# A change to a kernel

A Trainium2 kernel in raw Bass. Each change is traced through the code before it is run; then its result is given, and at the end why.

## The inputs

From the reference program:

~~~python
D_MODEL = 1024
BATCH = 1
SEQ = 256
DEPTH = 2
CHUNK = 64
Q_BLOCK = 2 * CHUNK
N_META = 16
HEAD_DIM = 64
ATT_W = D_MODEL // 2
ATT_HEADS = ATT_W // HEAD_DIM
CONV_W = D_MODEL // 4
CONV_K = 31
POOL_W = D_MODEL // 4
POOL_WINDOWS = (2, 4, 8, 16)
POOL_GROUPS = len(POOL_WINDOWS)
POOL_GROUP_W = POOL_W // POOL_GROUPS
N_BRANCH = 3
IN_W = 3 * ATT_W + ATT_HEADS + 2 * CONV_W + POOL_W + N_BRANCH * D_MODEL
D_FF = ((8 * D_MODEL // 3 + 127) // 128) * 128
N_EXPERTS = 8
TOP_K = 2
D_FF_EXPERT = 7 * D_MODEL // 2
N_DENSE = (DEPTH + 1) // 2
N_MOE = DEPTH // 2
NEG_INF = -1e30
kernel_name = "hybrid_fox_conformer_pool_moe_trunk"
_drawn_inputs = setup_inputs
def setup_inputs(seed: int = 0) -> dict:
    key = jax.random.key(seed)
    ks = iter(jax.random.split(key, 32))
    nrm = lambda shape, s: jax.random.normal(next(ks), shape, jnp.float32) * s
    gain = lambda shape: 1.0 + nrm(shape, 0.02)
    return {
        "x": nrm((BATCH, SEQ, D_MODEL), 1.0),
        "meta": nrm((N_META, D_MODEL), 1.0),
        "norm_mix": gain((DEPTH, D_MODEL)),
        "w_in": nrm((DEPTH, D_MODEL, IN_W), D_MODEL ** -0.5),
        "b_in": nrm((DEPTH, IN_W), 0.02),
        "q_norm": gain((DEPTH, HEAD_DIM)),
        "k_norm": gain((DEPTH, HEAD_DIM)),
        "w_attn_o": nrm((DEPTH, ATT_W, D_MODEL), ATT_W ** -0.5),
        "conv_w": nrm((DEPTH, CONV_K, CONV_W), CONV_K ** -0.5),
        "conv_b": nrm((DEPTH, CONV_W), 0.02),
        "conv_ln_g": gain((DEPTH, CONV_W)),
        "conv_ln_b": nrm((DEPTH, CONV_W), 0.02),
        "w_conv_o": nrm((DEPTH, CONV_W, D_MODEL), CONV_W ** -0.5),
        "pool_w": nrm((DEPTH, POOL_GROUPS, POOL_GROUP_W, POOL_GROUP_W), POOL_GROUP_W ** -0.5),
        "pool_scale": gain((DEPTH, POOL_W)),
        "w_pool_o": nrm((DEPTH, POOL_W, D_MODEL), POOL_W ** -0.5),
        "w_out": nrm((DEPTH, D_MODEL, D_MODEL), D_MODEL ** -0.5),
        "norm_ffn": gain((DEPTH, D_MODEL)),
        "w_ff_gate": nrm((N_DENSE, D_MODEL, D_FF), D_MODEL ** -0.5),
        "w_ff_up": nrm((N_DENSE, D_MODEL, D_FF), D_MODEL ** -0.5),
        "w_ff_down": nrm((N_DENSE, D_FF, D_MODEL), D_FF ** -0.5),
        "w_router": nrm((N_MOE, D_MODEL, N_EXPERTS), D_MODEL ** -0.5),
        "b_router": nrm((N_MOE, N_EXPERTS), 0.01),
        "w_e_gate": nrm((N_MOE, N_EXPERTS, D_MODEL, D_FF_EXPERT), D_MODEL ** -0.5),
        "w_e_up": nrm((N_MOE, N_EXPERTS, D_MODEL, D_FF_EXPERT), D_MODEL ** -0.5),
        "w_e_down": nrm((N_MOE, N_EXPERTS, D_FF_EXPERT, D_MODEL), D_FF_EXPERT ** -0.5),
    }
def setup_inputs(seed=0):
    import zlib
    import numpy as np
    out = dict(_drawn_inputs(seed))
    spreads = {}
    factors = {'q_norm': 4.259,
     'k_norm': 3.847,
     'pool_scale': 2.718,
     'conv_b': 3.209,
     'conv_ln_g': 3.131,
     'conv_ln_b': 4.129,
     'b_router': 2.857}
    for name, (base, spread) in spreads.items():
        noise = np.random.default_rng([zlib.crc32(name.encode()), seed]).standard_normal(out[name].shape)
        drawn = base * np.exp(spread * noise) if base else spread * noise
        out[name] = __import__('jax').numpy.asarray(drawn.astype(out[name].dtype))
    for name, factor in factors.items():
        out[name] = (out[name] * factor).astype(out[name].dtype)
    return out
~~~

## The kernel

This version passes the check below. Parts that the changes do not touch are left out, as marked.

~~~python
from contextlib import ExitStack
import numpy as np
import concourse.bass as bass
from concourse import mybir
# ... lines 5 to 10 stand in the diff
P = 128
BANK = 512
BANKS = 8
def trunk_program(nc, x, meta, norm_mix, w_in, b_in, q_norm, k_norm, w_attn_o, conv_w, conv_b, conv_ln_g,
                  conv_ln_b, w_conv_o, pool_w, pool_scale, w_pool_o, w_out, norm_ffn, w_ff_gate, w_ff_up,
                  w_ff_down, w_router, b_router, w_e_gate, w_e_up, w_e_down, out):
    _, SEQ, D = x.shape
    META = meta.shape[0]
    DEPTH, _, IN_W = w_in.shape
    HD = q_norm.shape[1]
    ATT_W = w_attn_o.shape[1]
    HEADS = ATT_W // HD
    TAPS, CONV_W = conv_w.shape[1:]
    GROUPS, GW = pool_w.shape[1:3]
    POOL_W = GROUPS * GW
    D_FF = w_ff_gate.shape[2]
    EXPERTS, D_FE = w_e_gate.shape[1], w_e_gate.shape[3]
    L = META + SEQ
    assert DEPTH == 2 and SEQ == 2 * P and META == 16 and 2 * HD == P and 2 * GW == P
    KD = D // P
    QT = ATT_W // P
    CT = CONV_W // P
    PT_ = POOL_W // P
    GT = 3 * KD
    FT = D_FF // P
    ET = D_FE // P
# ... lines 37 to 40 left out
    PAD_C = TAPS - 1
    PAD_P = 16
    EPS_RMS, EPS_LN = 1e-6, 1e-5
    NEG = -1e30
# ... lines 45 to 53 stand in the diff
        def cols(w, c0, n):
            return w[:, c0:c0 + n].rearrange("(k p) n -> p k n", p=P), w.shape[0] // P, n
        blocks.append((("conv", l), *cols(w_in[l], COL_CONV, 2 * CONV_W)))
        blocks.append((("pool", l), *cols(w_in[l], COL_POOL, POOL_W)))
        for i, part in enumerate("qkv"):
# ... lines 59 to 66 left out
        if l == 0:
            for i in range(0, FT, 4):
                n = min(4, FT - i) * P
                blocks.append((("ff_gate", i // 4), *cols(w_ff_gate[0], i * P, n)))
                blocks.append((("ff_up", i // 4), *cols(w_ff_up[0], i * P, n)))
            for half in range(2):
                for k in range(0, FT, 8):
# ... lines 74 to 90 stand in the diff
        order.append(("x", kt))
    for l in range(DEPTH):
        order += [("norm", l)] + ([("param", 0), ("param", 1)] if l == 0 else [])
        order += [("conv", l, i) for i in range(2 * CT)] + [("pool", l, i) for i in range(PT_)]
# ... lines 95 to 112 left out
        if l == 0:
            order += [("norm", "ffn")]
            for f in range(FT):
                order += [("ffg", f), ("ffu", f)]
            order += [("ffd", d) for d in range(KD)]
# ... lines 118 to 152 stand in the diff
        vtok = vtok_flat.rearrange("p (j n) -> p j n", j=3)
# ... lines 154 to 178 stand in the diff
        pw = sb("pw", [P, DEPTH, PT_, P])
        wr = sb("wr", [P, KD, EXPERTS])
        wrg = sb("wrg", [P, KD, EXPERTS])
# ... lines 182 to 188 left out
        frow = sb("frow", [HEADS, L])
        qgain = sb("qgain", [P, 2])
# ... lines 191 to 211 stand in the diff
        mx = sb("mx", [P, 2, 8])
        mi = sb("mi", [P, 2, 8], U32)
        mif = sb("mif", [P, 2, 8])
        oh0 = sb("oh0", [P, 2, EXPERTS])
        oh1 = sb("oh1", [P, 2, EXPERTS])
# ... lines 217 to 228 stand in the diff
        zeroed = sem("psum_zeroed")
        pw_zeroed = sem("pool_blocks_zeroed")
# ... lines 231 to 256 left out
        m_ready = sem("mixed_ready")
# ... lines 258 to 266 left out
        routed = sem("routed")
        comb_ready = sem("combine_ready")
# ... lines 269 to 285 stand in the diff
        C_MIX, C_FFN = 0, KD
        C_Q = 2 * KD
        C_K = C_Q + QT
# ... lines 289 to 321 left out
        for half in range(2):
# ... lines 323 to 325 left out
        def wait_used(eng, n):
            name = blocks[n][0]
            if name in down_used_at:
                eng.wait_ge(down_used, down_used_at[name])
# ... lines 330 to 337 stand in the diff
                eng.wait_ge(taken, n - BANKS + 1)
            return psum[n % BANKS]
        def ready_unit(eng, name):
            eng.wait_ge(psum_ready, unit[name] + 1)
            return psum[unit[name] % BANKS]
        def wait_taken(eng, name):
# ... lines 344 to 349 stand in the diff
            return (2, 1, 0) if l == 0 else (2, 1)
        def scored(l, h, n):
            return sum(len(score_tiles(i)) * HEADS for i in range(l)) + len(score_tiles(l)) * h + n
        class Steps:
            def __init__(self, eng, semaphore):
                self.eng, self.semaphore, self.n = eng, semaphore, 0
            def did(self, instruction):
                self.n += 1
                instruction.then_inc(self.semaphore, 1)
                return self.n
            def settle(self, n=None):
                self.eng.wait_ge(self.semaphore, self.n if n is None else n)
        def load_params(eng, l):
# ... lines 363 to 375 left out
            for g in range(GROUPS):
                b = GW * (g % 2)
                eng.dma_start(pw[b:b + GW, l, g // 2, b:b + GW], pool_w[l, g]).then_inc(s_par[l], 16)
        block = ctx.enter_context(nc.Block())
        @block.sync
        def _(sp):
            sp.dma_start(xload, x[0].rearrange("(j p) n -> p j n", p=P)).then_inc(s_x, 16)
            sp.dma_start(mload, meta).then_inc(s_x, 16)
            for n, (name, src, k, cols_) in enumerate(blocks):
                if n >= RING:
                    wait_used(sp, n - RING)
# ... lines 387 to 425 stand in the diff
        @block.gpsimd
        def _(pool):
            steps = Steps(pool, pool_step)
            pool.memset(ident[:, :], 0.0).then_inc(consts, 1)
            pool.memset(ones[:, :], 1.0).then_inc(consts, 1)
            pool.memset(mean_ones[:, :], 1.0 / CONV_W).then_inc(consts, 1)
            pool.memset(tri[:, :, :], 1.0).then_inc(consts, 1)
            pool.memset(upad[:, :, 0:PAD_C], 0.0).then_inc(consts, 1)
            pool.memset(ppad[:, :, 0:PAD_P], 0.0).then_inc(consts, 1)
            pool.iota(iota_i, pattern=[[1, SLOTS]], base=0, channel_multiplier=0).then_inc(consts, 1)
# ... lines 436 to 446 left out
            for l in range(DEPTH):
# ... lines 448 to 460 left out
                for g in range(GROUPS):
                    b, c, w = GW * (g % 2), g // 2, 2 ** (g + 1)
                    total = (psa, psb)[g % 2]
# ... lines 464 to 493 left out
        def _(pe):
# ... lines 495 to 497 left out
            def project(name, w, c0, rhs, kts, t0=0, out_rows=P):
                bank = free_unit(pe, name)
                for kt in range(kts):
                    mm = nc.tensor.matmul(bank[0:out_rows, t0:L], w[:, kt, c0:c0 + P], rhs(kt), start=(kt == 0), stop=(kt == kts - 1))
                mm.then_inc(psum_ready, 1)
            def norm_sum(name, k):
                bank = free_unit(pe, name)
                for kt in range(KD):
                    pe.wait_ge(sq_ready, k * KD + kt + 1)
                    mm = nc.tensor.matmul(bank[:, 0:L], ones[:, :], sq[:, kt, :], start=(kt == 0), stop=(kt == KD - 1))
# ... lines 508 to 511 left out
            for kt in range(KD):
# ... lines 513 to 515 left out
                for j in range(2):
                    tr = nc.tensor.transpose(bank[:, TOK[j + 1][0]:TOK[j + 1][0] + P], xload[:, j, c], ident[:, :])
# ... lines 518 to 523 left out
            for l in range(DEPTH):
# ... lines 525 to 610 left out
                def scores(h):
# ... lines 612 to 615 left out
                    for j in score_tiles(l):
                        a, n = TOK[j]
                        c0, keys = S_COL[j]
                        mm = nc.tensor.matmul(bank[0:n, c0:c0 + keys], qkT[b:b + HD, i, a:a + n], qkT[b:b + HD, QT + i, 0:keys],
# ... lines 620 to 670 left out
                if l == 0:
# ... lines 672 to 680 left out
                    for half in range(2):
                        banks = []
                        for k in range(KB):
# ... lines 684 to 686 left out
                            for d in range(4):
                                if k == 0:
                                    banks.append(free_unit(pe, ("ffd", 4 * half + d)))
                                for kt in range(ks):
# ... lines 691 to 693 left out
                                    mm = nc.tensor.matmul(banks[d][:, 0:L], w[:, kt, d * P:(d + 1) * P], hidden[:, f, :],
# ... lines 695 to 699 left out
            for n in range(4):
                j, half = n // 2, n % 2
                a = TOK[j + 1][0]
                bank = free_unit(pe, ("htok", n))
                for d in range(4):
                    if j == 0:
                        wait_taken(pe, residual(3, 4 * half + d))
                    tr = nc.tensor.transpose(bank[:, d * P:(d + 1) * P], hT[:, 4 * half + d, a:a + P], ident[:, :])
                tr.then_inc(psum_ready, 1)
            bank = free_unit(pe, ("logit",))
            pe.wait_ge(wrg_ready, 1)
            for j in range(2):
                a = TOK[j + 1][0]
                for kt in range(KD):
                    mm = nc.tensor.matmul(bank[:, j * EXPERTS:(j + 1) * EXPERTS], hT[:, kt, a:a + P], wrg[:, kt, :],
                                          start=(kt == 0), stop=(kt == KD - 1))
            mm.then_inc(psum_ready, 1)
# ... lines 717 to 816 stand in the diff
            steps = Steps(act_e, act_step)
            load_params(act_e, 0)
            def root(n):
                wait_taken(act_e, (("norm", 0), ("norm", "ffn"), ("norm", 1))[n])
                a_(rms[:, 0, :], rms[:, 0, :], ACT.Sqrt).then_inc(root_ready, 1)
            def squares(n):
                for kt in range(KD):
                    wait_taken(act_e, residual(n, kt))
                    a_(sq[:, kt, :], hT[:, kt, :], ACT.Square).then_inc(sq_ready, 1)
            for l in range(DEPTH):
# ... lines 827 to 867 left out
                if l == 0:
                    squares(1)
                    root(1)
                    for f in range(FT):
                        bank = ready_unit(act_e, ("ffg", f))
                        if f >= 2:
                            wait_taken(act_e, ("ffu", f - 2))
                        a_(silu[:, f % 2, :], bank[:, 0:L], ACT.Silu).then_inc(silu_ready, 1)
            for j in range(2):
                wait_taken(act_e, ("htok", 2 * j + 1))
                if j > 0:
                    act_e.wait_ge(ss_ready, j)
                a_(tok_sq, hacc[:, j, :], ACT.Square, accum_out=ss[:, j:j + 1]).then_inc(ss_ready, 1)
            act_e.wait_ge(sms_ready, 1)
# ... lines 882 to 896 stand in the diff
            steps = Steps(dve, dve_step)
            freed = [0]
            def frees(name, instruction, count=1):
                assert unit[name] == freed[0], (name, freed[0])
                freed[0] += count
                instruction.then_inc(taken, count)
            v.memset(pw[:, :, :, :].rearrange("p l c n -> p (l c n)"), 0.0).then_inc(pw_zeroed, 1)
            for i in range(BANKS):
                v.memset(psum[i][:, :], 0.0).then_inc(zeroed, 1)
# ... lines 906 to 939 left out
            for l in range(DEPTH):
# ... lines 941 to 948 left out
                last = [0] * CT
# ... lines 950 to 1032 left out
                for h in range(HEADS):
                    bank = ready_unit(dve, ("s", l, h))
                    tiles = score_tiles(l)
# ... lines 1036 to 1052 left out
                    frees(("pt", l, h), v.tensor_copy(pt[:, :], bank[:, 0:3 * P]))
                    bank = ready_unit(dve, ("ptm", l, h))
                    frees(("ptm", l, h), v.tensor_copy(ptm[:, t0:], bank[0:META, t0:L]))
# ... lines 1056 to 1074 left out
            steps.did(v.tensor_tensor(wrg[:, :, :], wr[:, :, :],
                                      par[:, 2 * (DEPTH - 1), C_FFN:C_FFN + KD].unsqueeze(2).broadcast_to([P, KD, EXPERTS]), ALU.mult))
            v.tensor_copy(lg[:, :, :], pos[:, :, 0:8]).then_inc(wrg_ready, 1)
            for n in range(4):
# ... lines 1079 to 1084 stand in the diff
            steps.did(v.reciprocal(srs[:, :], srt[:, :]))
            steps.settle()
            bank = ready_unit(dve, ("logit",))
# ... lines 1088 to 1093 left out
            v.tensor_tensor(gap[:, :], mx[:, :, 1], mx[:, :, 0], ALU.subtract).then_inc(gap_ready, 1)
# ... lines 1095 to 1113 left out
            steps.settle()
            for j in range(2):
                v.scalar_tensor_tensor(comb[:, j, 0:EXPERTS], oh1[:, j, :], pr1[:, j:j + 1], comb[:, j, 0:EXPERTS], ALU.mult, ALU.add)\
# ... lines 1117 to 1163 stand in the diff
def kernel(**inputs):
    import concourse.bacc as bacc
# ... lines 1166 to 1168 left out
    for name in _INS:
        a = np.ascontiguousarray(inputs[name])
        arrays[f"in_{name}"] = a
        args.append(nc.dram_tensor(f"in_{name}", a.shape, mybir.dt.from_np(a.dtype), kind="ExternalInput").ap())
# ... lines 1173 to 1176 left out
~~~

## The check

Each version is built for the chip and then run in the instruction-level simulator with its race detector on. The run must end, and the outputs must be finite and agree with the reference within bounds. A version can fail by a data race, a semaphore race, a deadlock, NaN or inf, wrong values, a read of memory that it has not written, or a refusal by the build. The simulator fills memory that was never written with NaN and refuses most reads of bytes that still belong to an earlier tile. The race detector takes semaphore waits and drains, with what follows from them, as order. Queue order serves between TensorE's matmuls and transposes, except in the row-tile case below; on another engine it does not order a compute instruction's write after an earlier compute instruction's read, whatever the distance. It also counts as data races, when nothing orders them, two engines on one PSUM bank and 32-partition quadrant, reads included; two matmuls from different row tiles of one tiling mode into one bank and quadrant; and two Pool instructions in which different Q7 cores both read or both write the same 16 partitions, the cores being counted from each operand's start partition. A wait on an engine's compute instruction covers its earlier compute instructions. Most reads of SBUF or PSUM bytes last written under another tensor's name are refused, padding included.

## Change 1, to the kernel above

~~~diff
--- before.py
+++ after.py
@@ -5,6 +5,7 @@
 ALU = mybir.AluOpType
 ACT = mybir.ActivationFunctionType
 F32 = mybir.dt.float32
+F32R = mybir.dt.float32r
 I32 = mybir.dt.int32
 U32 = mybir.dt.uint32
 AX_X = mybir.AxisListType.X
@@ -45,9 +46,7 @@
     TOK = [(0, META), (META, P), (META + P, P)]
     S_COL = {2: (0, L), 1: (L, META + P), 0: (L + META + P, META)}
     SW = L + META + P + META
-    WIDTHS = (128, 144, 160, 256)
     SLOTS = SEQ
-    assert WIDTHS[-1] == SLOTS
     BW = 4096
     blocks = []
     for l in range(DEPTH):
@@ -74,17 +73,21 @@
                     n = min(8, FT - k)
                     blocks.append((("ff_down", half, k // 8), *cols(w_ff_down[0][k * P:(k + n) * P, :], half * D // 2, D // 2)))
     RING = 5
-    ERING = 7
     index = {b[0]: n for n, b in enumerate(blocks)}
     NB = len(blocks)
+    HB = BW // 2
+    RAW, SPLIT = 7, 3
     FB = ET // 4
-    EB = 3 * FB
-    assert EB % ERING == 0
-    ESEQ = [("g", 0), ("u", 0)]
-    for i in range(1, FB):
-        ESEQ += [("g", i), ("u", i), ("d", i - 1)]
-    ESEQ.append(("d", FB - 1))
+    ESEQ = []
+    for i in range(FB):
+        ESEQ += [(kind, i, h) for kind in "gu" for h in range(2)]
+        ESEQ += [("d", i - 1, h) for h in range(2)] if i else []
+    ESEQ += [("d", FB - 1, h) for h in range(2)]
+    EB = len(ESEQ)
     epos = {b: n for n, b in enumerate(ESEQ)}
+    assert EB % RAW == 0 and EB % SPLIT == 0
+    MAX_JOBS = EXPERTS + 2 * SEQ // (P + 1)
+    TABLE = MAX_JOBS + 1
     order = []
     GATES_F, GATES_H = 5, GT - 2 * HEADS
     for kt in range(KD):
@@ -118,35 +121,23 @@
     order += [("htok", n) for n in range(4)] + [("logit",), ("pos",)]
     unit = {name: n for n, name in enumerate(order)}
     NU = len(order)
-    U_PG, U_H, U_Y, U_O = 4, 5, 5 + ET, 9 + ET
+    F_PG, F_T, F_O = 2, 3, 3 + FB
+    EF = F_O + 4
+    U_PG, U_H, U_T, U_O = 2, 3, 4, 3 + 2 * FB
     EU = U_O + 4
     ctx = ExitStack()
+    mixers = ExitStack()
     with ctx:
         def sb(name, shape, dt=F32):
             return ctx.enter_context(nc.sbuf_tensor(name, shape, dt))
+        def sbm(name, shape, dt=F32):
+            return mixers.enter_context(nc.sbuf_tensor(name, shape, dt))
         def sem(name):
             return ctx.enter_context(nc.semaphore(name))
         psum = [ctx.enter_context(nc.psum_tensor(f"bank{i}", [P, BANK], F32)) for i in range(BANKS)]
         ring = sb("ring", [P, RING, BW])
-        spare = sb("spare", [P, 2 * BW])
-        gates = spare[:, 0:GT * L].rearrange("p (b d t) -> p b d t", b=3, d=KD)
-        hidden = spare[:, 0:FT * L].rearrange("p (f t) -> p f t", f=FT)
-        xload = spare[:, 0:2 * D].rearrange("p (j n) -> p j n", j=2)
-        mload = spare[0:META, 2 * D:3 * D]
         hT = sb("hT", [P, KD, L])
-        hn = sb("hn", [P, KD, L])
-        qkT = sb("qkT", [P, 2 * QT, L])
-        mT = qkT
         vT = sb("vT", [P, QT, L])
-        fbm = sb("fbm", [P, HEADS, SW])
-        sq = fbm[:, :, 0:L]
-        conv_buf = sb("conv_buf", [P, 4 * CT, L])
-        conv_in = conv_buf[:, 0:2 * CT, :]
-        cy = conv_buf[:, 2 * CT:3 * CT, :]
-        csq = conv_buf[:, 3 * CT:4 * CT, :]
-        upad = sb("upad", [P, CT, PAD_C + L])
-        ppad = sb("ppad", [P, PT_, PAD_P + L])
-        poolo = sb("poolo", [P, PT_, L])
         att_buf = sb("att_buf", [P, QT * L + 3 * ATT_W])
         attT = att_buf[:, 0:QT * L].rearrange("p (i t) -> p i t", i=QT)
         vtok_flat = att_buf[:, QT * L:QT * L + 3 * ATT_W]
@@ -154,25 +145,16 @@
         WP = PT_ * (PAD_P + L)
         psa = vtok_flat[:, 0:WP].rearrange("p (c t) -> p c t", c=PT_)
         psb = vtok_flat[:, WP:2 * WP].rearrange("p (c t) -> p c t", c=PT_)
-        sc = sb("sc", [P, 2, SW])
-        pt = sb("pt", [P, 3 * P])
-        ptm = sb("ptm", [META, L])
-        rms = sb("rms", [P, 2, L])
-        rstd = sb("rstd", [P, 2, L])
-        silu = sb("silu", [P, 2, L])
-        silu_flat = silu[:, :, :].rearrange("p a t -> p (a t)")
         ident = sb("ident", [P, P])
         ones = sb("ones", [P, P])
         mean_ones = sb("mean_ones", [P, P])
         head_ones = sb("head_ones", [P, P])
         tri = sb("tri", [P, 3, L])
         strict = tri[:, 1, META - 1:META - 1 + P]
-        iota_i = rms[:, :, :].rearrange("p a t -> p (a t)")[:, 0:SLOTS].bitcast(I32)
         iota_f = sb("iota_f", [P, SLOTS])
         rcnt = sb("rcnt", [P, PT_, PAD_P])
         NA = 2 * KD + 3 * QT + 2 * CT + PT_ + GT + 3 * CT + PT_ + 2
         NT = TAPS * CT
-        rows = silu_flat[:, 0:2 * DEPTH * P].rearrange("p (r n) -> p r n", n=P)
         par = sb("par", [P, 2 * DEPTH, P])
         bf_bc = sb("bf_bc", [P, DEPTH, HEADS])
         wf = sb("wf", [P, DEPTH, KD, HEADS])
@@ -191,21 +173,8 @@
         nmax = sb("nmax", [P, 2, 3])
         rsum = sb("rsum", [P, 2, 3])
         rinv = sb("rinv", [P, 2, 3])
-        def flat(t):
-            return t[:, :, :].rearrange("p a t -> p (a t)")
-        hacc = att_buf[:, 0:2 * D].rearrange("p (j n) -> p j n", j=2)
-        xs = flat(qkT)[:, 0:2 * D].rearrange("p (j n) -> p j n", j=2)
-        gbc = flat(vT)[:, 0:D]
-        xg = hn[:, :, 0:SLOTS]
-        fbm_flat = flat(fbm)
-        yT = fbm_flat[:, 0:KD * SLOTS].rearrange("p (d s) -> p d s", d=KD)
-        psel = fbm_flat[:, KD * SLOTS:(KD + 2) * SLOTS].rearrange("p (j s) -> p j s", j=2)
-        pgat = fbm_flat[:, (KD + 2) * SLOTS:(KD + 4) * SLOTS].rearrange("p (j s) -> p j s", j=2)
-        ytok = flat(hT)[:, 0:2 * D].rearrange("p (s n) -> p s n", s=2)
-        act = flat(conv_buf)[:, 0:8 * SLOTS].rearrange("p (b f s) -> p b f s", b=2, f=4)
-        pgT = flat(tri)[:, 0:2 * SEQ].rearrange("p (s t) -> p s t", s=2)
-        esilu = silu_flat[:, 0:2 * SLOTS].rearrange("p (b s) -> p b s", b=2)
-        tok_sq = fbm_flat[:, 0:D]
+        job_table = sb("job_table", [P, 2, TABLE], I32)
+        n_jobs = sb("n_jobs", [P, 2], I32)
         small = {n: sb(n, [P, 2]) for n in ("ss", "sms", "srt", "srs", "gap", "pexp", "pden", "pr0", "pr1")}
         ss, sms, srt, srs, gap, pexp, pden, pr0, pr1 = (small[n] for n in small)
         lg = sb("lg", [P, 2, 8])
@@ -217,12 +186,62 @@
         comb = sb("comb", [P, 2, 2 * EXPERTS])
         mask = sb("mask", [P, 2, 2 * EXPERTS])
         pos = sb("pos", [P, 2, 2 * EXPERTS])
-        count = sb("count", [P, EXPERTS], I32)
+        spare = sbm("spare", [P, 2 * BW])
+        gates = spare[:, 0:GT * L].rearrange("p (b d t) -> p b d t", b=3, d=KD)
+        hidden = spare[:, 0:FT * L].rearrange("p (f t) -> p f t", f=FT)
+        xload = spare[:, 0:2 * D].rearrange("p (j n) -> p j n", j=2)
+        mload = spare[0:META, 2 * D:3 * D]
+        hn = sbm("hn", [P, KD, L])
+        qkT = sbm("qkT", [P, 2 * QT, L])
+        mT = qkT
+        fbm = sbm("fbm", [P, HEADS, SW])
+        sq = fbm[:, :, 0:L]
+        conv_buf = sbm("conv_buf", [P, 4 * CT, L])
+        conv_in = conv_buf[:, 0:2 * CT, :]
+        cy = conv_buf[:, 2 * CT:3 * CT, :]
+        csq = conv_buf[:, 3 * CT:4 * CT, :]
+        upad = sbm("upad", [P, CT, PAD_C + L])
+        ppad = sbm("ppad", [P, PT_, PAD_P + L])
+        poolo = sbm("poolo", [P, PT_, L])
+        sc = sbm("sc", [P, 2, SW])
+        pt = sbm("pt", [P, 3 * P])
+        ptm = sbm("ptm", [META, L])
+        rms = sbm("rms", [P, 2, L])
+        rstd = sbm("rstd", [P, 2, L])
+        silu = sbm("silu", [P, 2, L])
+        silu_flat = silu[:, :, :].rearrange("p a t -> p (a t)")
+        iota_i = rms[:, :, :].rearrange("p a t -> p (a t)")[:, 0:SLOTS].bitcast(I32)
+        rows = silu_flat[:, 0:2 * DEPTH * P].rearrange("p (r n) -> p r n", n=P)
+        def flat(t):
+            return t[:, :, :].rearrange("p a t -> p (a t)")
+        hacc = att_buf[:, 0:2 * D].rearrange("p (j n) -> p j n", j=2)
+        gbc = flat(vT)[:, 0:D]
+        raw = flat(ring)[:, 0:RAW * HB].rearrange("p (r n) -> p r n", r=RAW)
+        rest = flat(ring)[:, RAW * HB:RING * BW]
+        xs = rest[:, 0:2 * D].rearrange("p (j n) -> p j n", j=2)
+        hid = rest[:, 2 * D:2 * D + BANK]
+        esilu = rest[:, 2 * D + BANK:2 * D + 3 * BANK].rearrange("p (b n) -> p b n", b=2)
+        ytok = rest[:, 2 * D + 3 * BANK:3 * D + 3 * BANK]
+        psel = rest[:, 3 * D + 3 * BANK:3 * D + 3 * BANK + 2 * P].rearrange("p (j s) -> p j s", j=2)
+        pgat = rest[:, 3 * D + 3 * BANK + 2 * P:3 * D + 3 * BANK + 4 * P].rearrange("p (j s) -> p j s", j=2)
+        tok_sq = ytok
+        pgT = flat(tri)[:, 0:SEQ]
+        mixers.close()
+        cum = sb("cum", [P, 4, 2 * EXPERTS])
+        cmp = sb("cmp", [P, TABLE, EXPERTS])
+        jobf = sb("jobf", [P, 2, TABLE])
+        w_hi = sb("w_hi", [P, SPLIT, HB], F32R)
+        w_lo = sb("w_lo", [P, SPLIT, HB], F32R)
+        xg_hi = sb("xg_hi", [P, D], F32R)
+        xg_lo = sb("xg_lo", [P, D], F32R)
+        act_hi = sb("act_hi", [P, BANK], F32R)
+        act_lo = sb("act_lo", [P, BANK], F32R)
         s_x = sem("x_loaded")
         s_par = [sem(f"params_loaded{l}") for l in range(DEPTH)]
         s_out = sem("out_written")
         s_gbc = sem("ffn_gain_loaded")
-        slot_full = [sem(f"slot_full{i}") for i in range(ERING)]
+        slot_full = [sem(f"slot_full{i}") for i in range(RING)]
+        landed = [sem(f"expert_block_landed{i}") for i in range(RAW)]
         psum_ready = sem("psum_ready")
         taken = sem("units_taken")
         down_used = sem("down_block_used")
@@ -269,17 +288,15 @@
         sel_ready = sem("selection_ready")
         e_full = sem("expert_unit_ready")
         e_taken = sem("expert_units_taken")
-        e_down_used = sem("expert_down_used")
-        e_silu = sem("expert_silu_ready")
-        y_ready = sem("expert_out_ready")
-        yT_ready = sem("expert_out_copied")
+        hi_ready = sem("high_part_ready")
+        lo_ready = sem("low_part_ready")
+        split_used = sem("split_block_used")
+        e_scalar = sem("expert_scalar_step")
         N_PAR = [15 + 4, 15 + 4 + 2]
         def tokens_of(l):
             return 0 if l == 0 else META
-        def eslot(b, k):
-            i = b % ERING
-            flat_slot = ring[:, i, :] if i < RING else spare[:, (i - RING) * BW:(i - RING + 1) * BW]
-            return flat_slot.rearrange("p (k n) -> p k n", k=k)
+        def weight_rows(t, b):
+            return t[:, b % SPLIT, :].rearrange("p (k n) -> p k n", k=2 if ESEQ[b][0] == "d" else 4)
         def block_ap(name):
             _, _, k, n = blocks[index[name]]
             return ring[:, index[name] % RING, 0:k * n].rearrange("p (k n) -> p k n", k=k)
@@ -330,8 +347,6 @@
             else:
                 eng.wait_ge(psum_ready, unit[last_unit[name]] + 1)
         last_in_slot = {s: max(n for n in range(NB) if n % RING == s) for s in range(RING)}
-        used_before = {s: sum(n % RING == s for n in range(NB)) for s in range(RING)}
-        used_before.update({s: 0 for s in range(RING, ERING)})
         def free_unit(eng, name):
             n = unit[name]
             if n >= BANKS:
@@ -344,6 +359,14 @@
             eng.wait_ge(taken, unit[name] + 1)
         def wait_etaken(eng, e, u):
             eng.wait_ge(e_taken, e * EU + (u + 2))
+        def wait_split_used(eng, job, b):
+            eng.wait_ge(split_used, job * EB + (b + 1 + SPLIT))
+        A_X, A_Y = 0, 2 + 2 * FB
+        A_SILU = [2] + [2 * i + 1 for i in range(1, FB)]
+        A_TURN = [2 * i + 4 for i in range(FB - 1)] + [1 + 2 * FB]
+        EA = A_Y + 2
+        def wait_scalar(eng, job, n):
+            eng.wait_ge(e_scalar, job * EA + (n + 1))
         def residual(n, kt):
             return (("x", kt), ("out", 0, kt), ("ffd", kt), ("out", 1, kt))[n]
         def score_tiles(l):
@@ -387,39 +410,34 @@
                 dst = ring[:, n % RING, 0:k * cols_].rearrange("p (k n) -> p k n", k=k)
                 sp.dma_start(dst, src).then_inc(slot_full[n % RING], 16)
             def expert_block(e, b):
-                kind, i = ESEQ[b]
+                kind, i, h = ESEQ[b]
                 if kind == "d":
-                    src = w_e_down[0][bass.ds(e, 1), i * BANK:(i + 1) * BANK, :].rearrange("a (k p) n -> p (a k) n", p=P)
+                    r = (2 * i + h) * 2 * P
+                    src = w_e_down[0][bass.ds(e, 1), r:r + 2 * P, :].rearrange("a (k p) n -> p (a k) n", p=P)
                 else:
-                    w = w_e_gate if kind == "g" else w_e_up
-                    src = w[0][bass.ds(e, 1), :, i * BANK:(i + 1) * BANK].rearrange("a (k p) n -> p (a k) n", p=P)
-                sp.dma_start(eslot(b, 4 if kind == "d" else KD), src).then_inc(slot_full[b % ERING], 16)
-            def wait_expert_block(e, b):
-                kind, i = ESEQ[b]
-                if kind == "d" and i == FB - 1:
-                    sp.wait_ge(y_ready, e * 4 + 4)
-                elif kind == "d":
-                    sp.wait_ge(e_down_used, e * (FB - 1) + (i + 1))
-                else:
-                    sp.wait_ge(e_full, e * EU + (U_H + 4 * i + 4))
-            for b in range(ERING):
-                if b < RING:
-                    wait_used(sp, last_in_slot[b])
-                else:
-                    sp.wait_ge(m_ready, DEPTH * KD)
+                    w, r = (w_e_gate if kind == "g" else w_e_up), h * D // 2
+                    src = w[0][bass.ds(e, 1), r:r + D // 2, i * BANK:(i + 1) * BANK].rearrange("a (k p) n -> p (a k) n", p=P)
+                dst = raw[:, b % RAW, :].rearrange("p (k n) -> p k n", k=2 if kind == "d" else 4)
+                sp.dma_start(dst, src).then_inc(landed[b % RAW], 16)
+            for b in range(RAW):
+                wait_used(sp, last_in_slot[b // 2])
                 expert_block(0, b)
-            with sp.Fori(0, EXPERTS - 1) as e:
-                for b in range(ERING, EB):
-                    wait_expert_block(e, b - ERING)
-                    expert_block(e, b)
-                for b in range(ERING):
-                    wait_expert_block(e, b + EB - ERING)
-                    expert_block(e + 1, b)
-            for b in range(ERING, EB):
-                wait_expert_block(EXPERTS - 1, b - ERING)
+            sp.wait_ge(routed, 3)
+            last = sp.value_load(n_jobs[0:1, 1:2], min_val=EXPERTS - 1, max_val=MAX_JOBS - 1)
+            with sp.Fori(0, last) as job:
+                e_up, e_down = (sp.value_load(job_table[0:1, 0, bass.ds(job, 1)], min_val=0, max_val=EXPERTS - 1) for _ in range(2))
+                for b in range(RAW, EB):
+                    sp.wait_ge(lo_ready, job * EB + (b - RAW + 1))
+                    expert_block(e_down if ESEQ[b][0] == "d" else e_up, b)
+                e1 = sp.value_load(job_table[0:1, 0, bass.ds(job + 1, 1)], min_val=0, max_val=EXPERTS - 1)
+                for b in range(RAW):
+                    sp.wait_ge(lo_ready, job * EB + (b + EB - RAW + 1))
+                    expert_block(e1, b)
+            for b in range(RAW, EB):
+                sp.wait_ge(lo_ready, last * EB + (b - RAW + 1))
                 expert_block(EXPERTS - 1, b)
             for n, (j, half) in enumerate((j, half) for j in range(2) for half in range(2)):
-                wait_etaken(sp, EXPERTS - 1, U_O + n)
+                wait_etaken(sp, last, U_O + n)
                 sp.dma_start(out[0, j * P:(j + 1) * P, half * BANK:(half + 1) * BANK],
                              hacc[:, j, half * BANK:(half + 1) * BANK]).then_inc(s_out, 16)
             sp.wait_ge(s_out, 4 * 16)
@@ -717,100 +735,82 @@
             bank = free_unit(pe, ("pos",))
             pe.wait_ge(mask_ready, 2)
             for c, terms in enumerate((((strict, 0),), ((ones[:, :], 0), (strict, 1)), ((ones[:, :], 0), (ones[:, :], 1)))):
+                if c == 2:
+                    mm.then_inc(split_used, SPLIT)
                 for n, (lhs, j) in enumerate(terms):
                     mm = nc.tensor.matmul(bank[:, c * EXPERTS:(c + 1) * EXPERTS], lhs, mask[:, j, 0:EXPERTS],
                                           start=(n == 0), stop=(n == len(terms) - 1))
             mm.then_inc(psum_ready, 1)
-            pe.wait_ge(routed, 2)
+            pe.wait_ge(routed, 3)
             pe.wait_ge(xs_ready, 1)
             pe.wait_ge(taken, NU)
-            def expert(e, width):
-                def unit_bank(u):
-                    if u < 4:
-                        if u == 0:
-                            wait_etaken(pe, e, -1)
-                    else:
-                        wait_etaken(pe, e, u - 4)
-                    return psum[u % 4]
-                def landed(b):
-                    pe.wait_ge(slot_full[b % ERING], e * (16 * (EB // ERING)) + 16 * (used_before[b % ERING] + b // ERING + 1))
-                pe.wait_ge(sel_ready, e * 4 + 4)
-                for u in range(4):
-                    bank = unit_bank(u)
-                    for d in range(2):
-                        kt = 2 * u + d
+            jobs = pe.value_load(n_jobs[0:1, 0:1], min_val=EXPERTS, max_val=MAX_JOBS)
+            def split_matmuls(bank, terms, w_h, w_l, first, last):
+                n, total = 0, 3 * len(terms)
+                for which in range(2):
+                    for x_h, x_l, k, c in terms:
+                        for lhs in ((x_h, x_l), (x_h,))[which]:
+                            w = (w_h, w_l)[which]
+                            mm = nc.tensor.matmul(bank[:, :], lhs, w[:, k, c:c + BANK], start=(first and n == 0), stop=(last and n == total - 1))
+                            n += 1
+                return mm
+            with pe.Fori(0, jobs) as job:
+                def block_split(b):
+                    pe.wait_ge(lo_ready, job * EB + (b + 1))
+                pe.wait_ge(sel_ready, job * 4 + 4)
+                wait_etaken(pe, job, -1)
+                for u in range(2):
+                    bank = psum[4 + u]
+                    for d in range(4):
+                        kt = 4 * u + d
                         for j in range(2):
-                            mm = nc.tensor.matmul(bank[:, d * SLOTS:d * SLOTS + width], xs[:, j, kt * P:(kt + 1) * P],
-                                                  psel[:, j, 0:width], start=(j == 0), stop=(j == 1))
+                            mm = nc.tensor.matmul(bank[:, d * P:(d + 1) * P], xs[:, j, kt * P:(kt + 1) * P],
+                                                  psel[:, j, :], start=(j == 0), stop=(j == 1))
                     mm.then_inc(e_full, 1)
-                bank = unit_bank(U_PG)
-                tiles = [(s, min(P, width - s * P)) for s in range(-(-width // P))]
-                for s, n in tiles:
-                    for j in range(2):
-                        tr = nc.tensor.transpose(bank[0:n, s * SEQ + j * P:s * SEQ + (j + 1) * P], pgat[:, j, s * P:s * P + n], ident[:, :])
+                for j in range(2):
+                    tr = nc.tensor.transpose(psum[3][:, j * P:(j + 1) * P], pgat[:, j, :], ident[:, :])
                 tr.then_inc(e_full, 1)
+                def product(kind, i, bank):
+                    for h in range(2):
+                        b = epos[kind, i, h]
+                        block_split(b)
+                        terms = [(xg_hi[:, k * P:(k + 1) * P], xg_lo[:, k * P:(k + 1) * P], k - 4 * h, 0) for k in range(4 * h, 4 * h + 4)]
+                        split_matmuls(bank, terms, weight_rows(w_hi, b), weight_rows(w_lo, b), h == 0, h == 1).then_inc(split_used, 1)
+                def turn(i):
+                    wait_etaken(pe, job, U_H + 2 * i)
+                    for f in range(4):
+                        tr = nc.tensor.transpose(psum[3][:, f * P:(f + 1) * P], hid[:, f * P:(f + 1) * P], ident[:, :])
+                    tr.then_inc(e_full, 1)
                 def down(i):
-                    b = epos["d", i]
-                    landed(b)
-                    w = eslot(b, 4)
-                    for d in range(KD):
-                        for f in range(4):
-                            if d == 0:
-                                wait_etaken(pe, e, U_H + 4 * i + f)
-                            mm = nc.tensor.matmul(psum[4 + d // 2][:, d % 2 * SLOTS:d % 2 * SLOTS + width],
-                                                  w[:, f, d * P:(d + 1) * P], act[:, i % 2, f, 0:width],
-                                                  start=(i == 0 and f == 0 and d % 2 == 0), stop=(i == FB - 1 and f == 3),
-                                                  skip_group_check=True)
-                        if i == FB - 1 and d % 2 == 1 and d < KD - 1:
-                            mm.then_inc(y_ready, 1)
-                    mm.then_inc(y_ready if i == FB - 1 else e_down_used, 1)
+                    wait_etaken(pe, job, U_T + 2 * i)
+                    for h in range(2):
+                        b = epos["d", i, h]
+                        block_split(b)
+                        for half in range(2):
+                            terms = [(act_hi[:, f * P:(f + 1) * P], act_lo[:, f * P:(f + 1) * P], f - 2 * h, half * BANK)
+                                     for f in range(2 * h, 2 * h + 2)]
+                            mm = split_matmuls(psum[6 + half], terms, weight_rows(w_hi, b), weight_rows(w_lo, b),
+                                               i == 0 and h == 0, i == FB - 1 and h == 1)
+                        mm.then_inc(split_used, 1)
+                wait_etaken(pe, job, 1)
                 for i in range(FB):
-                    bg, bu = epos["g", i], epos["u", i]
-                    landed(bg)
-                    landed(bu)
-                    for f in range(4):
-                        bank = unit_bank(U_H + 4 * i + f)
-                        for col, b in ((0, bg), (SLOTS, bu)):
-                            w = eslot(b, KD)
-                            for kt in range(KD):
-                                if i == 0 and f == 0 and col == 0:
-                                    wait_etaken(pe, e, kt // 2)
-                                mm = nc.tensor.matmul(bank[:, col:col + width], w[:, kt, f * P:(f + 1) * P], xg[:, kt, 0:width],
-                                                      start=(kt == 0), stop=(kt == KD - 1))
-                        mm.then_inc(e_full, 1)
+                    product("g", i, psum[i % 2])
+                    if i > 0:
+                        turn(i - 1)
+                    product("u", i, psum[2])
                     if i > 0:
                         down(i - 1)
+                turn(FB - 1)
                 down(FB - 1)
-                units = [(s, half) for s, n in tiles for half in range(2)]
-                for u, (s, half) in enumerate(units):
-                    n = tiles[s][1]
-                    bank = unit_bank(U_Y + u)
-                    for d in range(4):
-                        if s == 0:
-                            pe.wait_ge(yT_ready, e * 4 + (2 * half + d // 2 + 1))
-                        tr = nc.tensor.transpose(bank[0:n, d * P:(d + 1) * P], yT[:, 4 * half + d, s * P:s * P + n], ident[:, :])
-                    tr.then_inc(e_full, 1 if u < len(units) - 1 else 5 - len(units))
+                wait_etaken(pe, job, U_PG)
                 for u in range(4):
                     j, half = u // 2, u % 2
-                    bank = unit_bank(U_O + u)
                     if u < 2:
-                        wait_etaken(pe, e, U_Y + 2 * (len(tiles) - 1) + half)
-                    for s, n in tiles:
-                        mm = nc.tensor.matmul(bank[:, 0:BANK], pgT[0:n, s, j * P:(j + 1) * P], ytok[0:n, s, half * BANK:(half + 1) * BANK],
-                                              start=(s == 0), stop=(s == len(tiles) - 1))
-                    mm.then_inc(e_full, 1)
-            def by_width(e, tokens, widths):
-                if len(widths) == 1:
-                    expert(e, widths[0])
-                    return
-                with pe.If(tokens <= widths[0]):
-                    expert(e, widths[0])
-                with pe.Else():
-                    by_width(e, tokens, widths[1:])
-                    pe.nop()
-            with pe.Fori(0, EXPERTS) as e:
-                tokens = pe.value_load(count[0:1, bass.ds(e, 1)], min_val=0, max_val=SLOTS)
-                by_width(e, tokens, WIDTHS)
+                        wait_scalar(pe, job, A_Y + half)
+                    else:
+                        wait_etaken(pe, job, U_O + u - 2)
+                    nc.tensor.matmul(psum[4 + u % 2][:, :], pgT[:, j * P:(j + 1) * P], ytok[:, half * BANK:(half + 1) * BANK],
+                                     start=True, stop=True).then_inc(e_full, 1)
         @block.scalar
         def _(act_e):
             a_ = nc.scalar.activation
@@ -882,15 +882,34 @@
             a_(srt[:, :], sms[:, :], ACT.Sqrt).then_inc(srt_ready, 1)
             act_e.wait_ge(gap_ready, 1)
             a_(pexp[:, :], gap[:, :], ACT.Exp).then_inc(pexp_ready, 1)
-            with act_e.Fori(0, EXPERTS) as e:
-                for f in range(ET):
-                    act_e.wait_ge(e_full, e * EU + (U_H + f + 1))
-                    if f >= 2:
-                        wait_etaken(act_e, e, U_H + f - 2)
-                    a_(esilu[:, f % 2, :], psum[(U_H + f) % 4][:, 0:SLOTS], ACT.Silu).then_inc(e_silu, 1)
-                for n in range(4):
-                    act_e.wait_ge(y_ready, e * 4 + (n + 1))
-                    a_(yT[:, 2 * n:2 * n + 2, :], psum[4 + n][:, :].rearrange("p (d s) -> p d s", d=2), ACT.Copy).then_inc(yT_ready, 1)
+            act_e.wait_ge(routed, 3)
+            jobs = act_e.value_load(n_jobs[0:1, 0:1], min_val=EXPERTS, max_val=MAX_JOBS)
+            with act_e.Fori(0, jobs) as job:
+                split = [0]
+                def high_parts(upto):
+                    for b in range(split[0], min(upto + 1, EB)):
+                        act_e.wait_ge(landed[b % RAW], job * (16 * (EB // RAW)) + 16 * (b // RAW + 1))
+                        wait_split_used(act_e, job, b - SPLIT)
+                        a_(w_hi[:, b % SPLIT, :], raw[:, b % RAW, :], ACT.Copy).then_inc(hi_ready, 1)
+                        split[0] = b + 1
+                high_parts(1)
+                for u in range(2):
+                    act_e.wait_ge(e_full, job * EF + (u + 1))
+                    a_(xg_hi[:, u * BANK:(u + 1) * BANK], psum[4 + u][:, :], ACT.Copy).then_inc(e_scalar, 1)
+                for i in range(FB + 1):
+                    if i < FB:
+                        end = epos["g", i, 1]
+                        high_parts(end + 2)
+                        wait_split_used(act_e, job, end)
+                        a_(esilu[:, i % 2, :], psum[i % 2][:, :], ACT.Silu).then_inc(e_scalar, 1)
+                    if i == FB:
+                        high_parts(EB - 1)
+                    if i > 0:
+                        act_e.wait_ge(e_full, job * EF + (F_T + i))
+                        a_(act_hi[:, :], psum[3][:, :], ACT.Copy).then_inc(e_scalar, 1)
+                for half in range(2):
+                    wait_split_used(act_e, job, EB - 1)
+                    a_(ytok[:, half * BANK:(half + 1) * BANK], psum[6 + half][:, :], ACT.Copy).then_inc(e_scalar, 1)
         @block.vector
         def _(dve):
             v = nc.vector
@@ -1079,6 +1098,8 @@
                 j, half = n // 2, n % 2
                 bank = ready_unit(dve, ("htok", n))
                 frees(("htok", n), v.tensor_copy(hacc[:, j, half * BANK:(half + 1) * BANK], bank[:, :]))
+            for t in (cum, jobf):
+                steps.did(v.memset(t[:, :, :], 0.0))
             dve.wait_ge(ss_ready, 2)
             v.tensor_scalar(sms[:, :], ss[:, :], 1.0 / D, EPS_RMS, ALU.mult, ALU.add).then_inc(sms_ready, 1)
             dve.wait_ge(srt_ready, 1)
@@ -1117,47 +1138,74 @@
                  .then_inc(comb_ready, 1)
             bank = ready_unit(dve, ("pos",))
             v.tensor_copy(pos[:, :, 0:EXPERTS], bank[:, 0:2 * EXPERTS].rearrange("p (j e) -> p j e", j=2)).then_inc(routed, 1)
-            v.tensor_copy(count[:, :], bank[:, 2 * EXPERTS:3 * EXPERTS]).then_inc(routed, 1)
+            steps.did(v.tensor_scalar(cum[:, 0, EXPERTS:], bank[:, 2 * EXPERTS:3 * EXPERTS], float(P), 1.0, ALU.is_gt, ALU.add))
+            for n in range(3):
+                steps.settle()
+                steps.did(v.tensor_tensor(cum[:, n + 1, EXPERTS:], cum[:, n, EXPERTS:], cum[:, n, EXPERTS - 2 ** n:2 * EXPERTS - 2 ** n], ALU.add))
+            steps.settle()
+            v.tensor_copy(n_jobs[:, 0:1], cum[:, 3, 2 * EXPERTS - 1:])
+            v.tensor_scalar(n_jobs[:, 1:2], cum[:, 3, 2 * EXPERTS - 1:], -1.0, None, ALU.add).then_inc(routed, 1)
+            steps.did(v.tensor_tensor(cmp[:, :, :], iota_f[:, 0:TABLE].unsqueeze(2).broadcast_to([P, TABLE, EXPERTS]),
+                                      cum[:, 3, EXPERTS:].unsqueeze(1).broadcast_to([P, TABLE, EXPERTS]), ALU.is_ge))
+            steps.settle()
+            steps.did(v.tensor_reduce(jobf[:, 0, :], cmp[:, :, :], AX_X, ALU.add))
+            steps.settle()
+            steps.did(v.tensor_tensor(jobf[:, 1, 1:], jobf[:, 0, 1:], jobf[:, 0, 0:TABLE - 1], ALU.is_equal))
+            steps.settle()
+            v.tensor_copy(job_table[:, :, :], jobf[:, :, :]).then_inc(routed, 1)
             dve.wait_ge(s_gbc, 16)
             for j in range(2):
                 ins = v.scalar_tensor_tensor(xs[:, j, :], hacc[:, j, :], srs[:, j:j + 1], gbc, ALU.mult, ALU.mult)
                 if j == 0:
                     ins.then_inc(xs_ready, 1)
             frees(("pos",), ins)
-            dve.wait_ge(routed, 2)
+            dve.wait_ge(routed, 3)
             dve.wait_ge(comb_ready, 2)
             assert freed[0] == NU
-            def select(e):
+            def select(e, part):
                 for dst, src in ((psel, mask), (pgat, comb)):
                     for j in range(2):
-                        v.tensor_scalar(dst[:, j, :], iota_f[:, :], pos[:, j, bass.ds(e, 1)], src[:, j, bass.ds(e, 1)],
+                        v.tensor_scalar(dst[:, j, :], iota_f[:, bass.ds(part * P, P)], pos[:, j, bass.ds(e, 1)], src[:, j, bass.ds(e, 1)],
                                         ALU.is_equal, ALU.mult).then_inc(sel_ready, 1)
-            select(0)
+            select(0, 0)
             v.tensor_copy(lg[:, :, :], pos[:, :, 0:8]).then_inc(e_taken, 1)
-            with dve.Fori(0, EXPERTS) as e:
-                def unit_ready(u):
-                    dve.wait_ge(e_full, e * EU + (u + 1))
-                    return psum[u % 4]
+            jobs = dve.value_load(n_jobs[0:1, 0:1], min_val=EXPERTS, max_val=MAX_JOBS)
+            with dve.Fori(0, jobs) as job:
+                split = [0]
+                def low_parts(upto):
+                    for b in range(split[0], min(upto + 1, EB)):
+                        dve.wait_ge(hi_ready, job * EB + (b + 1))
+                        v.tensor_tensor(w_lo[:, b % SPLIT, :], raw[:, b % RAW, :], w_hi[:, b % SPLIT, :].bitcast(F32),
+                                        ALU.subtract).then_inc(lo_ready, 1)
+                        split[0] = b + 1
+                def unit_ready(n):
+                    dve.wait_ge(e_full, job * EF + (n + 1))
+                low_parts(0)
+                for u in range(2):
+                    wait_scalar(dve, job, A_X + u)
+                    c = slice(u * BANK, (u + 1) * BANK)
+                    v.tensor_tensor(xg_lo[:, c], psum[4 + u][:, :], xg_hi[:, c].bitcast(F32), ALU.subtract).then_inc(e_taken, 1)
+                unit_ready(F_PG)
+                v.tensor_copy(pgT, psum[3][:, 0:SEQ]).then_inc(e_taken, 1)
+                for i in range(FB + 1):
+                    if i > 0:
+                        low_parts(epos["g", i, 1] + 2 if i < FB else EB - 2)
+                        wait_scalar(dve, job, A_TURN[i - 1])
+                        v.tensor_tensor(act_lo[:, :], psum[3][:, :], act_hi[:, :].bitcast(F32), ALU.subtract).then_inc(e_taken, 1)
+                    if i < FB:
+                        end = epos["u", i, 1]
+                        low_parts(end + 2)
+                        wait_split_used(dve, job, end)
+                        wait_scalar(dve, job, A_SILU[i])
+                        v.tensor_tensor(hid, psum[2][:, :], esilu[:, i % 2, :], ALU.mult).then_inc(e_taken, 1)
+                low_parts(EB - 1)
+                e = dve.value_load(job_table[0:1, 0, bass.ds(job + 1, 1)], min_val=0, max_val=EXPERTS)
+                part = dve.value_load(job_table[0:1, 1, bass.ds(job + 1, 1)], min_val=0, max_val=1)
+                select(e, part)
                 for u in range(4):
-                    bank = unit_ready(u)
-                    v.tensor_copy(xg[:, 2 * u:2 * u + 2, :], bank[:, :].rearrange("p (d s) -> p d s", d=2)).then_inc(e_taken, 1)
-                bank = unit_ready(U_PG)
-                v.tensor_copy(pgT[:, :, :], bank[:, :].rearrange("p (s t) -> p s t", s=2)).then_inc(e_taken, 1)
-                for f in range(ET):
-                    if f % 4 == 0 and f >= 8:
-                        dve.wait_ge(e_down_used, e * (FB - 1) + (f // 4 - 1))
-                    bank = unit_ready(U_H + f)
-                    dve.wait_ge(e_silu, e * ET + (f + 1))
-                    v.tensor_tensor(act[:, f // 4 % 2, f % 4, :], bank[:, SLOTS:2 * SLOTS], esilu[:, f % 2, :], ALU.mult).then_inc(e_taken, 1)
-                    if f == ET - 8:
-                        select(e + 1)
-                for u in range(4):
-                    bank = unit_ready(U_Y + u)
-                    v.tensor_copy(ytok[:, u // 2, u % 2 * BANK:(u % 2 + 1) * BANK], bank[:, :]).then_inc(e_taken, 1)
-                for u in range(4):
-                    bank = unit_ready(U_O + u)
+                    unit_ready(F_O + u)
                     h = hacc[:, u // 2, u % 2 * BANK:(u % 2 + 1) * BANK]
-                    v.tensor_tensor(h, bank[:, :], h, ALU.add).then_inc(e_taken, 1)
+                    v.tensor_tensor(h, psum[4 + u % 2][:, :], h, ALU.add).then_inc(e_taken, 1)
 _INS = ["x", "meta", "norm_mix", "w_in", "b_in", "q_norm", "k_norm", "w_attn_o", "conv_w", "conv_b", "conv_ln_g",
         "conv_ln_b", "w_conv_o", "pool_w", "pool_scale", "w_pool_o", "w_out", "norm_ffn", "w_ff_gate", "w_ff_up",
         "w_ff_down", "w_router", "b_router", "w_e_gate", "w_e_up", "w_e_down"]
~~~

### Trace

1. Hunks in order.
 - F32R added; WIDTHS dropped.
 - Expert stream: RAW=7 landing slots of HB=2048, SPLIT=3, new ESEQ, MAX_JOBS, TABLE.
 - New unit numbers (EF, EU). Mixer tensors move to a `mixers` stack, closed before `cum`, `cmp`, `jobf`, `w_hi`, `w_lo`, `xg_*`, `act_*`.
 - `raw`, `xs`, `hid`, `esilu`, `ytok`, `psel`, `pgat` become views of `ring`; `pgT` of `tri`.
 - Semaphores `landed`, `hi_ready`, `lo_ready`, `split_used`, `e_scalar`; helper waits.
 - SP loads by job; PE gathers, multiplies hi/lo and scatters on banks 0-7; ACT makes high parts, silu, `ytok`; DVE makes the job table, low parts, `hid`, the adds.

2. Constants. ET=28, FB=7. ESEQ has 4 blocks for i=0, 6 for each of i=1..6 and 2 at the end: EB=42, divisible by 7 and 3. MAX_JOBS=8+512//129=11, TABLE=12. At most three experts can exceed 128 of 512 assignments, and none exceeds 256, so one or two jobs each suffice.

3. Does the reused space hold stale readers? L=272, SW=432. The new tensors take 64+96+24+6144+6144+1024+1024+512+512=15544 floats. The mixers begin with spare 8192, hn 2176, qkT 2176, fbm 3456, 16000 in all, so new bytes stay within those four. The first new write is `steps.did(v.memset(t[:, :, :], 0.0))`, after the four `htok` units. Those transposes wait for `residual(3, ...)`, which needs PE's last output products, which consume mT. The removed SP line `sp.wait_ge(m_ready, DEPTH * KD)` guarded spare; here the writers are DVE after `htok`, and ACT after `routed` 3. The exact m_ready wait on PE is in left-out lines, but mT is PE's operand there, so gates are finished by then. `tok_sq` no longer lies in fbm. Memory peak is unchanged apart from `job_table` and `n_jobs`, about 0.1 KiB.

4. Ring views. Ring holds 20480 floats; raw takes 14336; rest has 6144, of which 2048+512+1024+1024+256+256=5120 are used. Raw block b lies in old slot b//2 (b=6 in slot 3's first half), and SP does `wait_used(sp, last_in_slot[b // 2])`. xs and ytok lie in slots 3 and 4; their first writers (ACT `tok_sq`, DVE `select` and xs) follow `htok`, so PE has finished every ring block. Bytes keep the name `ring`.

5. Job table. `cum[:, 0, 8:]` is 1 plus (count > 128). Three shifted adds (1, 2, 4) read zeros from columns 0..7, written by the memset, with `steps.settle()` before each. Column 15 of row 3 is the job count. `jobf[0,t]` counts experts with cum <= t, the expert of job t; `jobf[1,t]` is 1 where it equals its predecessor; `jobf[1,0]` is the memset zero. Each read follows a settle. `routed` rises at pos, n_jobs and job_table, to 3, and each `value_load` follows a wait for 3. At t=jobs the index is at most 11 of 12 and the expert is 8, inside the 16 columns. Columns 8..15 of pos, mask and comb are written in unseen lines; the removed `select(e + 1)` reached the same column 8.

6. Semaphore totals per job.
 - e_taken: xg_lo 2, pgT 1, hid 7, act_lo 7, adds 4 = 21 = EU. Order: hid0 is 3, act_lo0 is 4, hid1 is 5, act_lo6 is 16, adds from 17=U_O.
 - e_full: 2+1+7+4=14=EF.
 - split_used: 28+14=42, plus the 3 from `mm.then_inc(split_used, SPLIT)`; wait value job*42+b+4 fits.
 - e_scalar: xg_hi 0,1; silu0 2; silu1 3, act_hi0 4; silu6 13, act_hi5 14; act_hi6 15; ytok 16,17. A_SILU and A_TURN match; EA=18.
 - landed: 6 loads per slot per job, so `16 * (EB // RAW)` agrees. Each has one producer stream and no two loads in flight, because SP waits lo_ready of the block seven earlier.

7. Does the lookahead lock at the start? ACT makes hi 0,1, then waits for gathers, which need only sel_ready 4 and e_taken 1. DVE does lo 0, then xg_lo and pgT. ACT's `high_parts(3)` needs block 0 used: g0h0 needs lo 0 and xg_lo, both done. DVE's `low_parts(5)` needs hi 4, behind silu0, which needs block 1 used, which needs lo 1 only. hi 5 needs block 2, lo 2. hi 7 needs block 4, whose lo 4 comes in the same DVE run. No cycle.

8. Middle trip, i=2 (g2 at 10,11). ACT `high_parts(13)`: hi 11 needs d0h0 (8), which needs act_lo0 and lo 8. act_lo0 waits act_hi0, issued by ACT at i=1. lo 8 and 9 follow act_lo0 and need hi 8,9, free once 5 and 6 are used. hi 13 needs block 10; DVE reaches lo 10 after hid1, which needs block 7 and silu1. It moves.

9. Last trip. g6=34,35, u6=36,37, d5=38,39, d6=40,41. ACT `high_parts(41)` needs 38 used, with lo 38 from DVE's `low_parts(39)` and act_lo5. Turn 6 needs hid6, which needs 37 used and silu6. DVE `low_parts(40)` needs hi 40, free after 37. Then act_lo6, lo 41, ytok. The next job's seven loads need lo 35..41. The cycle suspicion closes here.

10. Reuse hazards.
 - w_hi[b%3]: ACT waits for block b-3 used; PE had waited its lo_ready, which covers DVE's read.
 - w_lo follows hi_ready, inheriting that wait.
 - hid: DVE waits `wait_split_used(dve, job, end)` for u_i, which PE runs after turn(i-1).
 - act_hi: ACT waits turn(i-1), after down(i-2).
 - esilu: two buffers; ACT waits g_i used, behind turn(i-2), which waited hid(i-2).
 - psel and pgat: `select` runs after `unit_ready(F_PG)`, by which time PE has read both.
 - xs: its second half is covered by `pe.wait_ge(taken, NU)`.

11. PSUM banks. Bank i%2: g_2 overwrites silu0's bank after turn(0) waited hid0, which waited silu0. Bank 2: u_i follows turn(i-1), hence hid(i-1). Bank 3: turn(i-1) follows down(i-2), hence act_lo(i-2) and act_hi; turn(0) waits hid0, which follows pgT. Banks 4,5: outputs follow xg_lo; u=2,3 wait the adds of u=0,1. Banks 6,7: ytok reads follow split_used 41, and the next job starts only after all 21 e_taken. One full bank holds one group.

12. Values and operands. The gather yields [d, slot]; gate/up yield [slot, 512]; four transposes give [ff, slot]; down rows (2i+h)*256 match f=2h,2h+1. Hi*hi + lo*hi + hi*lo drops only lo*lo. pgT is [slot, token]; strict starts at tri column 287, beyond pgT's 256. Each DVE instruction has one PSUM input at most, within the limit on the PSUM page of the Trainium skill. The Trainium skill does not say how float32r rounds; both F32R parts are written under that dtype before use.

13. Forecast: no fault found. The riskiest new accesses are writes into the closed mixers' bytes, closed by `act_e.wait_ge(routed, 3)` and the `htok` units, and the three-slot split, closed by `wait_split_used(act_e, job, b - SPLIT)`. Remaining doubt lies in float32r handling and the builder's dynamic loop bound.

Verdict before the run: it passes the check (chance of passing: 80 in 100).

### Result

The version passed the check.

## Why change 1 passed

A near version deadlocked:

~~~text
DeadlockException: Deadlock detected!
simulate(): machine quiescent with 31 timeline(s) still parked — deadlock:
  core 0 I-3954: parked on SemWait { wait: SyncWait { sync_type: semaphore, id: 164, ant_name: Some("low_part_ready"), wait_mode: sem_ge_reg, wait_value: None, wait_reg: Some("PE_tmp_3951") }, receive_overhead_ns: 29 }
  core 0 I-471: parked on SemWait { wait: SyncWait { sync_type: semaphore, id: 164, ant_name: Some("low_part_ready"), wait_mode: sem_ge_reg, wait_value: None, wait_reg: Some("SP_tmp_468") }, receive_overhead_ns: 0 }
[cut]
~~~

From that version to this one (the hunks that bear on the fault; 4 others are left out):

~~~diff
--- before.py
+++ after.py
@@ -903,8 +903,9 @@
                         wait_split_used(act_e, job, end)
                         a_(esilu[:, i % 2, :], psum[i % 2][:, :], ACT.Silu).then_inc(e_scalar, 1)
+                    if i == FB:
+                        high_parts(EB - 1)
                     if i > 0:
                         act_e.wait_ge(e_full, job * EF + (F_T + i))
                         a_(act_hi[:, :], psum[3][:, :], ACT.Copy).then_inc(e_scalar, 1)
-                high_parts(EB)
                 for half in range(2):
                     wait_split_used(act_e, job, EB - 1)
@@ -1188,6 +1190,5 @@
                 for i in range(FB + 1):
                     if i > 0:
-                        if i < FB:
-                            low_parts(epos["g", i, 1] + 2)
+                        low_parts(epos["g", i, 1] + 2 if i < FB else EB - 2)
                         wait_scalar(dve, job, A_TURN[i - 1])
                         v.tensor_tensor(act_lo[:, :], psum[3][:, :], act_hi[:, :].bitcast(F32), ALU.subtract).then_inc(e_taken, 1)
@@ -1198,4 +1199,5 @@
                         wait_scalar(dve, job, A_SILU[i])
                         v.tensor_tensor(hid, psum[2][:, :], esilu[:, i % 2, :], ALU.mult).then_inc(e_taken, 1)
+                low_parts(EB - 1)
                 e = dve.value_load(job_table[0:1, 0, bass.ds(job + 1, 1)], min_val=0, max_val=EXPERTS)
                 part = dve.value_load(job_table[0:1, 1, bass.ds(job + 1, 1)], min_val=0, max_val=1)
~~~

The easiest place to break is the tail of a job, where high parts, low parts, turns and down products depend on each other in a ring. For FB = 7 the last blocks are d5 at 38, 39 and d6 at 40, 41. PE issues `down(5)` before `turn(6)`, and `down(5)` needs low part 38.

In the passing version `if i == FB: high_parts(EB - 1)` stands before ACT's wait for turn 6, so high part 38 can be made first.

In the near version ACT called `high_parts(EB)` only after act_hi6. That copy waits for turn 6, which PE issues behind `down(5)`. `down(5)` waits for low part 38, and DVE's `low_parts(39)` waits for high part 38. That closes a cycle.

The message fits: I-3954, with a PE register, and I-471, with an SP register, are parked on `low_part_ready`. SP's refill needs the same count. That PE stops at block 38 is likely, since the message names no block.

A second gap lay behind it: DVE's last call was `low_parts(39)`, so low parts 40 and 41 were never made. `low_parts(... EB - 2)` and `low_parts(EB - 1)` now supply them. Each gap alone was not run. The rule, that a queue stalls behind its own wait, comes from the code's order and the message.

On a chip. No chip run of this version is shown, and a pass in the simulator leaves that open.

The trace in hindsight. Step 9 decided it: it placed "ACT high_parts(41)" and low parts 38 to 41 correctly.

Step 7: gathers "need only sel_ready 4 and e_taken 1" is false for the first job; PE also waits `routed` 3, `xs_ready` and `taken` NU. "needs lo 1 only" is false as well: block 1 follows block 0 and `wait_etaken(pe, job, 1)`. All are met.

Step 11: "One full bank holds one group" is false for the gathers: banks 4 and 5 each take four groups of two matmuls, run one after another, so none is left open.

Step 3's memory sum is slightly off: it leaves out that `count`, 32 bytes a partition, is dropped.

Step 3's m_ready wait on PE and step 5's columns 8 to 15 rested on left-out lines. The pass settles the float32r and loop-bound doubts for the simulator and build only.

To carry over. When engines run a staggered lookahead in a loop, trace the last trip on every engine: check that each operand is produced before its producer waits on a later step of its consumer, and that every block index up to the end is produced at all.
